# A change to a kernel

A Trainium2 kernel in raw Bass. Each change is traced through the code before it is run; then its result is given, and at the end why.

## The inputs

From the reference program:

~~~python
D_MODEL = 1024
BATCH = 1
SEQ = 256
DEPTH = 2
MOBA_HEADS = 8
HEAD_DIM = 64
MOBA_BLOCK = 256
MOBA_TOPK = 3
MOBA_Q_CHUNK = 16
MLA_HEADS = 8
MLA_Q_LORA = 384
MLA_KV_LORA = 256
MLA_NOPE = 64
MLA_ROPE = 32
MLA_V = 64
ROPE_THETA = 10000.0
DIFF_HEADS = 4
DIFF_QK = 64
DIFF_V = 2 * DIFF_QK
PLE_DIM = 256
Q_BLOCK = 128
NORM_EPS = 1e-5
NEG = -1e30
MOBA_W = MOBA_HEADS * HEAD_DIM
MLA_W = MLA_HEADS * MLA_V
DIFF_W = DIFF_HEADS * DIFF_V
DIFF_QK_W = DIFF_HEADS * 2 * DIFF_QK
IN_SIZES = (MOBA_W, MOBA_W, MOBA_W, MOBA_W,
            MLA_Q_LORA, MLA_KV_LORA, MLA_ROPE, MLA_W,
            DIFF_QK_W, DIFF_QK_W, DIFF_W, DIFF_W)
IN_WIDTH = sum(IN_SIZES)
N_BRANCH = 3
ALPHA = (2 * DEPTH) ** 0.25
BETA = (8 * DEPTH) ** -0.25
D_MIX = D_MODEL
GROUP_DIM = 64
W_A = D_MIX // 4
W_SSD = D_MIX // 2
W_CONF = D_MIX - W_A - W_SSD
A_CONV = 3
SSD_HEAD_DIM = 64
SSD_HEADS = W_SSD // SSD_HEAD_DIM
SSD_GROUPS = 2
SSD_STATE = 128
SSD_CONV = 4
SSD_CHUNK = 128
CONF_KERNEL = 31
def setup_inputs(seed=0):
    out = dict(first_inputs(seed))
    for name, value in second_inputs(seed + 1).items():
        if name != "x":
            out[name + "_2"] = value
    return out
def setup_inputs(seed=0):
    import zlib
    import numpy as np
    out = dict(_drawn_inputs(seed))
    spreads = {}
    factors = {'mla_q_norm_g': 8.0,
     'mla_kv_norm_g': 8.0,
     'diff_lambda': 2.862,
     'diff_subln_g': 8.0,
     'b_merge': 8.0,
     'conf_ln_g_2': 4.339,
     'conf_ln_b_2': 5.741,
     'norm_final_2': 8.107,
     'conv_ssd_b_2': 3.349,
     'ssd_norm_w_2': 3.432,
     'norm_ffn_2': 2.703}
    for name, (base, spread) in spreads.items():
        noise = np.random.default_rng([zlib.crc32(name.encode()), seed]).standard_normal(out[name].shape)
        drawn = base * np.exp(spread * noise) if base else spread * noise
        out[name] = __import__('jax').numpy.asarray(drawn.astype(out[name].dtype))
    for name, factor in factors.items():
        out[name] = (out[name] * factor).astype(out[name].dtype)
    return out
~~~

## The kernel

This version passes the check below. Parts that the changes do not touch are left out, as marked.

~~~python
from contextlib import ExitStack
import numpy as np
import concourse.bass as bass
from concourse import mybir
F32 = mybir.dt.float32
ACT = mybir.ActivationFunctionType
ALU = mybir.AluOpType
AX = mybir.AxisListType
P = 128
S = 256
TT = S // P
D = 1024
DT = D // P
LAYERS = 2
HEADS = 8
HD = 64
# ... lines 17 to 22 left out
EXPERTS = 8
TOP = 2
FFE = 3584
# ... lines 26 to 28 left out
SPLITS_E = 3
UNITS_E = 42
SLOT = 2048
# ... lines 32 to 41 left out
C_IDENT, C_DIST, C_MASK, C_TRI, C_MASKT, C_ROT, C_COS, C_SIN, C_LAM, C_DESC, C_IOTA, C_END = (
# ... lines 43 to 64 left out
    half = ROPE // 2
# ... lines 66 to 84 left out
    def at(self, turn, n):
        return turn * self.per + n
# ... lines 87 to 90 left out
        self.bank = [(own or {}).get(n, i % banks) for i, n in enumerate(self.names)]
# ... lines 92 to 108 left out
        before = [i for i in range(g) if self.bank[i] == self.bank[g]]
# ... lines 110 to 171 left out
def build_kernel(nc, a, out):
    ctx = ExitStack()
    with ctx:
# ... lines 175 to 180 left out
        def signal(name, per=0):
            return Signal(sem(name), per)
        bank = [ctx.enter_context(nc.psum_tensor(f"bank{i}", [P, 512], F32)) for i in range(8)]
# ... lines 184 to 190 left out
        xT = sb("xT", [P, DT, S])
# ... lines 192 to 194 left out
        sq = sb("sq", [P, DT, S])
# ... lines 196 to 198 left out
        ident = cst[:, C_IDENT:C_IDENT + P]
# ... lines 200 to 254 left out
        yeh = sb_r("result_e_high", [P, D], m0)
# ... lines 256 to 263 left out
        yel = (yel0, yel1)
# ... lines 265 to 273 left out
        over_n = m2.enter_context(nc.sbuf_tensor("over_n", [P, 4], mybir.dt.int32))
# ... lines 275 to 302 left out
        put = sb_r("put", [P, S], m2)
        hd = sb("hd", [P, 512], m2)
        hdTh = sb_r("hidden_turned_high", [P, 4, P], m2)
        hdTl = sb_r("hidden_turned_low", [P, 4, P], m2)
# ... lines 307 to 310 left out
        xgh, xgl = (xgh0, xgh1), (xgl0, xgl1)
        wlast = rs2[:, :, :].rearrange("p a s -> p (a s)")
        lsum = over[:, 3, :]
        ewh = sb_r("expert_weights_high", [P, SPLITS_E, SLOT], m2)
        ewl = sb_r("expert_weights_low", [P, SPLITS_E, SLOT], m2)
# ... lines 316 to 319 left out
        eh_done, el_done, e_used = (signal(n, UNITS_E) for n in (
# ... lines 321 to 373 left out
        def views(b, n=2):
            return bank[b][:, :].rearrange("p (t s) -> p t s", t=n)
# ... lines 376 to 402 left out
        HS = FFE // 512
# ... lines 404 to 411 left out
                return w_free.h, RING + kinds[:v + 1].count("plain")
            return lo_done.h, 2 * kinds[:v + 1].count("split")
        OVER = TOP * S // (P + 1)
        def source(name, layer, c0, cols, k):
# ... lines 416 to 423 stand in the diff
        G2 = Groups(ORDER2, full2, {"a": d2a, "v": d2v}, BANKS2)
        rt_full = signal("router_full")
        over_ready = signal("over_list_ready")
        def unit_used(eng, turn, m, s=0):
            eng.wait_ge(e_used.h, turn * UNITS_E + s * 6 + (m + 1))
        @block.sync
        def _(sp):
            sp.dma_start(cst[:, 0:P], a["cst"][:, 0:P]).then_inc(ident_in, 16)
            sp.dma_start(y[:, 0:DT, :].rearrange("p (t a) s -> p t (a s)", t=TT),
                         a["x"][0].rearrange("(t p) d -> p t d", p=P)).then_inc(x_in, 16)
            for layer in range(LAYERS):
                for u, (name, c0, cols, k) in enumerate(UNITS1[layer]):
                    sp.wait_ge(*slot_freed(layer * N_UNITS1 + u))
# ... lines 437 to 439 left out
                    sp.dma_start(unit_view(u % RING, cols, k), dram.rearrange("(k p) n -> p k n", p=P)).then_inc(
                        landed[u % RING].h, 16)
                    if layer == 0 and u == RING - 1:
                        sp.dma_start(cst[:, P:], a["cst"][:, P:]).then_inc(cst_in, 16)
            for u, unit in enumerate(units2):
                sp.wait_ge(*slot_freed(first_units + u))
                sp.dma_start(unit_view(u % RING, unit[3], unit[4]), source(*unit)).then_inc(
                    landed[u % RING].h, 16)
                if unit[0] == "w_out_2" and unit[2] == 512:
                    sp.wait_ge(full2.h, full2.at(unit[1], G2.index("z1") + 1))
                    sp.dma_start(wo3, source("w_out_2", unit[1], 768, 256, 8)).then_inc(wo3_in.h, 16)
            sp.dma_start(wr_flat, source("moe_router_2", 0, 0, 8, 8)).then_inc(router_in, 16)
            def load(turn, e, m, name, half, step, s=0):
# ... lines 453 to 459 left out
                if not (isinstance(turn, int) and turn * UNITS_E + m < RING_E):
                    sp.wait_ge(el_done.h, turn * UNITS_E + s * 6 + (m - RING_E + 1))
                sp.dma_start(view, dram.rearrange("o (k p) n -> p (o k) n", p=P)).then_inc(
                    landed_e[slot_e(m)].h, 16)
            def expert(turn, e, ahead=None, done=0):
                with sp.Fori(0, HS - 1 - done) as s:
                    for j, (name, half) in enumerate(STEP_E):
                        load(turn, e, 4 + 6 * done + j, name, half, s + (done if name == "moe_w_down_2" else done + 1), s)
                for j, (name, half) in enumerate(STEP_E):
                    if ahead is not None:
                        down = name == "moe_w_down_2"
                        load(turn, e if down else ahead, UNITS_E - 2 + j, name, half, HS - 1 if down else 0)
                if ahead is None:
                    for n in range(2):
                        load(turn, e, UNITS_E - 2 + n, "moe_w_down_2", 1 - n, HS - 1)
            FIRST_E = (("moe_w_gate_2", 0), ("moe_w_gate_2", 1), ("moe_w_up_2", 0), ("moe_w_up_2", 1))
            sp.wait_ge(full2.h, full2.at(1, G2.index("ab") + 1))
            for m in range(3):
                load(0, 0, m, *FIRST_E[m], 0)
            sp.wait_ge(full2.h, full2.at(1, G2.index("wo0") + 1))
            load(0, 0, 3, *FIRST_E[3], 0)
            sp.wait_ge(full2.h, full2.at(1, G2.index("wo1") + 1))
            load(0, 0, 4, "moe_w_gate_2", 0, 1)
            sp.wait_ge(full2.h, full2.at(1, G2.index("wo2") + 1))
# ... lines 484 to 486 left out
            expert(0, 0, 1, done=1)
            with sp.Fori(1, EXPERTS - 1) as e:
                expert(e, e, e + 1)
            expert(EXPERTS - 1, EXPERTS - 1)
            sp.wait_ge(over_ready.h, 1)
            n_over = sp.value_load(over_n[0:1, 0:1], min_val=0, max_val=OVER)
            with sp.Fori(0, OVER) as k:
                with sp.If(n_over > k):
                    e = sp.value_load(over_n[0:1, bass.ds(k + 1, 1)], min_val=0, max_val=EXPERTS - 1)
                    for m in range(4):
# ... lines 497 to 503 stand in the diff
        par2_in = signal("mixer_params_landed", 16)
        sq_ready, std_ready = signal("norm_squares", 4), signal("norm_std", 1)
        halved, diag_ready = signal("params_halved", 1), signal("conf_diagonals_ready", 1)
# ... lines 507 to 520 left out
        mo_t, mo_g, mo_h, hT_full, hT_high, hT_ready = (signal(n, HS) for n in (
# ... lines 522 to 525 left out
        put_full, put_ready = signal("gates_turned", 1), signal("gatesT_ready", 1)
        ye_high, ye_done = signal("result_e_high", 2), signal("result_e_out", 2)
        comb_full = signal("combine_full", 4)
        comb = signal("combined", 4)
# ... lines 530 to 533 left out
        last_sum, last_log, last_std, last_in = (
# ... lines 535 to 537 left out
        fin_full = signal("result_full")
        @block.tensor
        def _(pe):
            owed = [None]
            def mm(dst, w, x, start, stop, share=False):
                ins = pe.matmul(dst, w, x, start=start, stop=stop, skip_group_check=share)
                if owed[0]:
                    ins.then_inc(owed[0].h, 1)
                    owed[0] = None
                return ins
            def split_project(b, slot, lo_at, x, count):
                wh, wl = (w[:, slot, :].rearrange("p (k n) -> p k n", n=S) for w in (whi, wlo))
                for t in range(2):
                    pe.wait_ge(lo_done.h, lo_at + t)
                    cols = slice(t * P, (t + 1) * P)
# ... lines 553 to 557 left out
            def split_project_first(b, slot, lo_at, x, count, wait_high, wait_low):
                wh, wl = (w[:, slot, :].rearrange("p (k n) -> p k n", n=S) for w in (whi, wlo))
                pe.wait_ge(lo_done.h, lo_at + 1)
                for kk in range(DT):
                    if kk % 2 == 0:
                        wait_high(kk // 2)
                    for t in range(2):
                        cols = slice(t * P, (t + 1) * P)
# ... lines 566 to 575 left out
            def split_half(b, half, slot, lo_at, x, count):
                wh, wl = (w[:, slot, :].rearrange("p (k n) -> p k n", n=512) for w in (whi, wlo))
                pe.wait_ge(lo_done.h, lo_at + half)
                for t in range(2):
                    cols = slice(half * S + t * P, half * S + (t + 1) * P)
# ... lines 581 to 588 left out
            def split_values(b, slot, lo_at, x, count):
                wh, wl = (w[:, slot, :].rearrange("p (k n) -> p k n", n=S) for w in (whi, wlo))
# ... lines 591 to 612 left out
            def layer_body(layer):
# ... lines 614 to 646 left out
                def scores(n):
# ... lines 648 to 660 left out
                    def qk(m):
# ... lines 662 to 664 left out
                        part = slice(HD * (m % 2), HD * (m % 2) + HD)
# ... lines 666 to 983 left out
            def down(slot, lo_at, h_at, x):
                wh, wl = (w[:, slot, :].rearrange("p (k n) -> p k n", n=D) for w in (whi, wlo))
                for half in range(2):
# ... lines 987 to 989 left out
                    for t in range(half, DT, 2):
                        cols = slice(t * P, (t + 1) * P)
                        for kk in range(2):
                            mm(views(4 + t // 2)[:, half, :], wh[:, kk, cols], hfh[:, x, kk, :], False, False, share=True)
                            mm(views(4 + t // 2)[:, half, :], wh[:, kk, cols], hfl[:, x, kk, :], False, False, share=True)
                            ins = mm(views(4 + t // 2)[:, half, :], wl[:, kk, cols], hfh[:, x, kk, :], False, False,
                                     share=True)
# ... lines 997 to 1048 left out
            def gather(pair, part, buf, banks=(6, 7)):
                if part == 0:
                    pe.wait_ge(picked.h, picked.at(pair, 2))
                for n, b in enumerate(banks):
                    for kk in range(2):
                        k = 4 * part + 2 * n + kk
                        for t in range(TT):
                            cols = slice(k * P, (k + 1) * P)
# ... lines 1057 to 1060 left out
            def turn_places(turn, pair, buf, half):
                pe.wait_ge(picked.h, picked.at(pair, half + 1))
                pe.wait_ge(gates_in.h, gates_in.at(pair, half + 1))
                slots = slice(half * P, half * P + P)
                for t in range(TT):
                    pe.transpose(bank[5][:, t * P:(t + 1) * P], pick[:, buf, t, slots].bitcast(F32), ident)
                for t in range(TT):
                    ins = mm(bank[5][:, S:S + 2], pick[:, buf, t, slots].bitcast(F32), gsel[:, buf, t, :], t == 0,
                             t == TT - 1)
                ins.then_inc(put_full.h, 1)
            def combine(turn, js, banks):
                for j, b in zip(js, banks):
                    for t in range(2):
                        part = 2 * j + t
# ... lines 1075 to 1078 left out
            def x_of(side):
                buf, half = side
                slots = slice(half * P, half * P + P)
                return xgh[buf][:, :, slots], xgl[buf][:, :, slots]
            def project_e(turn, m, half, b, side, s=0):
                wh, wl = (w[:, m % SPLITS_E, :].rearrange("p (k n) -> p k n", n=512) for w in (ewh, ewl))
                pe.wait_ge(eh_done.h, turn * UNITS_E + s * 6 + (m + 1))
                xh_e, xl_e = x_of(side)
                for kk in range(4):
                    k = 4 * half + kk
                    mm(bank[b][:, :], xh_e[:, k, :], wh[:, kk, :], k == 0, False)
                    mm(bank[b][:, :], xl_e[:, k, :], wh[:, kk, :], False, False)
                pe.wait_ge(el_done.h, turn * UNITS_E + s * 6 + (m + 1))
                for kk in range(4):
                    k = 4 * half + kk
                    ins = mm(bank[b][:, :], xh_e[:, k, :], wl[:, kk, :], False, k == DT - 1)
                ins.then_inc(e_used.h, 1)
            def down_e(turn, m, half, s=0, first=False):
                wh, wl = (w[:, m % SPLITS_E, :].rearrange("p (k n) -> p k n", n=D) for w in (ewh, ewl))
                pe.wait_ge(eh_done.h, turn * UNITS_E + s * 6 + (m + 1))
                for kk in range(2):
                    for n in range(2):
                        cols = slice(n * 512, n * 512 + 512)
                        mm(bank[3 + n][:, :], hdTh[:, 2 * half + kk, :], wh[:, kk, cols], first and kk == 0, False,
                           share=True)
                        mm(bank[3 + n][:, :], hdTl[:, 2 * half + kk, :], wh[:, kk, cols], False, False, share=True)
                pe.wait_ge(el_done.h, turn * UNITS_E + s * 6 + (m + 1))
                for kk in range(2):
                    for n in range(2):
# ... lines 1108 to 1113 stand in the diff
                    ins = pe.transpose(bank[2][:, c * P:(c + 1) * P], hd[:, c * P:(c + 1) * P], ident)
                ins.then_inc(hT_full.h, 1)
            def first_step(turn, pair, side):
                gather(pair, 0, side[0])
                gather(pair, 1, side[0], (4, 5))
                pe.wait_ge(xgl_ready.h, xgl_ready.at(pair, 4))
                for m in range(4):
                    project_e(turn, m, m % 2, m // 2, side)
            def middle_step(turn, side, s):
                pe.wait_ge(mo_g.h, turn * HS + s + 2)
# ... lines 1124 to 1127 left out
                pe.wait_ge(hT_ready.h, turn * HS + s + 2)
# ... lines 1129 to 1131 left out
            def expert(turn, pair, side, before=None, following=None, ahead=None):
                pe.wait_ge(mo_g.h, turn * HS + 1)
# ... lines 1134 to 1136 left out
                if before is not None:
                    pe.wait_ge(ye_done.h, ye_done.at(turn, 0))
                    pe.wait_ge(put_ready.h, put_ready.at(turn, 0))
                    combine(before, (0, 1, 2), (5, 6, 7))
                project_e(turn, 6, 0, 1, side)
                pe.wait_ge(hT_ready.h, turn * HS + 1)
                down_e(turn, 7, 1, first=True)
                project_e(turn, 8, 1, 1, side)
                if before is not None:
                    pe.wait_ge(comb.h, comb.at(before, 1))
                    combine(before, (3,), (5,))
                down_e(turn, 9, 0)
                if ahead is not None:
                    if before is not None:
                        pe.wait_ge(comb.h, comb.at(before, 3))
                    gather(ahead, 0, ahead % 2)
                if ahead is not None:
# ... lines 1154 to 1165 stand in the diff
                    project_e(turn, 40, 0, 0, following)
                    turn_hidden(turn, HS - 1)
                    project_e(turn, 41, 1, 0, following)
                    project_e(turn, 42, 0, 1, following)
                    pe.wait_ge(hT_ready.h, turn * HS + HS)
                    down_e(turn, 43, 1)
# ... lines 1172 to 1181 stand in the diff
                pe.wait_ge(ye_done.h, ye_done.at(turn, 1))
                combine(turn, (0, 1), (5, 6))
                pe.wait_ge(ye_done.h, ye_done.at(turn, 2))
                combine(turn, (2, 3), (7, 0))
            first_step(0, 0, (0, 0))
            pe.wait_ge(over_ready.h, 1)
            n_over = pe.value_load(over_n[0:1, 0:1], min_val=0, max_val=OVER)
            for e in range(EXPERTS):
                at = [((n // 2) % 2, n % 2) for n in (e, e + 1)]
                expert(e, e // 2, at[0], e - 1 if e else None, at[1] if e + 1 < EXPERTS else None,
                       e // 2 + 1 if e % 2 and e + 1 < EXPERTS else None)
            with pe.Fori(0, OVER) as k:
                with pe.If(n_over > k):
                    finish(k + (EXPERTS - 1))
# ... lines 1196 to 1209 stand in the diff
                return nc.scalar.activation(dst, src, func, **kw)
            def copy(dst, src, scale=1.0):
                return nc.scalar.activation(dst, src, ACT.Copy, scale=scale)
            def split(slot, landed_at, q_slot, free, halves=(0, 1), width=P):
                act.wait_ge(landed[slot].h, landed_at)
                for t in halves:
                    if free:
                        free(t)
                    copy(half_of(whi[:, q_slot, :], t, width), half_of(ring[:, slot, :], t, width)).then_inc(
# ... lines 1219 to 1239 left out
            def drain(layer, name, dst, scale=1.0, rows=slice(0, P)):
                b = G1.wait_full(act, layer, name)
                copy(dst, views(b)[rows], scale).then_inc(dr_a.h, 1)
            def drain_ple(layer, j):
                drain(layer, f"pl{j}", pleT[:, 2 * j:2 * j + 2, :])
            def inv_std(dst, src, e, log, at_log):
                fn(dst, src, ACT.Ln, bias=eps[:, e:e + 1]).then_inc(log, 1)
# ... lines 1247 to 1250 left out
            for b in range(4):
                act.wait_ge(x0_full, b + 1)
                copy(xT[:, 2 * b:2 * b + 2, :], views(4 + b)).then_inc(x_ready.h, 2)
# ... lines 1254 to 1257 left out
            def layer_body(layer):
                def exps(n):
                    act.wait_ge(sc_max.h, sc_max.at(layer, n + 1))
                    for m in range(4):
                        fn(sc[:, m, 0:S], sc[:, m, 0:S], ACT.Exp, bias=nmax[:, m:m + 1],
                           accum_out=psum_[:, m:m + 1])
                        ins = fn(sc[:, m, S:384], sc[:, m, S:384], ACT.Exp, bias=nmax[:, 4 + m:5 + m],
                                 accum_out=psum_[:, 4 + m:5 + m])
# ... lines 1266 to 1285 left out
                def branch_high(n, c):
                    part = slice(4 * c, 4 * c + 4)
# ... lines 1288 to 1302 left out
                scale = HD ** -0.5
# ... lines 1304 to 1436 left out
                ahead = layer + 1 < LAYERS
# ... lines 1438 to 1584 left out
            def gate(step, half, b):
                act.wait_ge(ff_full.h, step)
                fn(ta[:, half], views(b), ACT.Tanh, scale=0.5).then_inc(ff_t.h, 1)
# ... lines 1588 to 1620 left out
            def high(turn, m, s=0):
                act.wait_ge(landed_e[slot_e(m)].h, turn * (16 * UNITS_E // RING_E) + s * 16 + 16 * (m // RING_E + 1))
                if not (isinstance(turn, int) and turn * UNITS_E + m < SPLITS_E):
                    unit_used(act, turn, m - SPLITS_E, s)
                copy(ewh[:, m % SPLITS_E, :], ring_e[:, slot_e(m), :]).then_inc(eh_done.h, 1)
# ... lines 1626 to 1628 left out
            fn(lg[:, :, 6, 0:1], lg[:, :, 5, 0:1], ACT.Exp).then_inc(rt_exp.h, 1)
            act.wait_ge(htok_full.h, 4)
            for n in range(4):
                copy(htokh[:, n // 2, (n % 2) * 512:(n % 2) * 512 + 512], bank[4 + n][:, :]).then_inc(htok_ready.h, 1)
            def gathered(pair, part, buf, banks=(6, 7)):
                for n, b in enumerate(banks):
                    act.wait_ge(xg_full.h, xg_full.at(pair, 2 * part + n + 1))
                    k = 4 * part + 2 * n
                    copy(xgh[buf][:, k:k + 2, :], views(b)).then_inc(xg_ready.h, 1)
# ... lines 1638 to 1650 stand in the diff
                act.wait_ge(put_full.h, put_full.at(turn, 1))
                if before is not None:
                    act.wait_ge(ye_done.h, ye_done.at(turn, 0))
                copy(gcol[:, 0:1], bank[5][:, S + half:S + half + 1])
                copy(put[:, :], bank[5][:, 0:S]).then_inc(put_ready.h, 1)
# ... lines 1656 to 1659 left out
                    high(turn, m)
            def middle_step(turn, s):
                turned(turn, s + 1)
                high(turn, 13, s)
# ... lines 1664 to 1670 stand in the diff
                high(turn, 7)
                tanh(turn, 1, 5)
                for m in range(8, 13):
                    high(turn, m)
                if ahead is not None:
                    gathered(ahead, 0, ahead % 2)
                if ahead is not None:
                    middle_step(turn, 0)
                    gathered(ahead, 1, ahead % 2)
                with act.Fori(0 if ahead is None else 1, HS - 3 if last else HS - 1) as s:
                    middle_step(turn, s)
                if not last:
                    places(turn, half, before)
                if last:
                    turned(turn, HS - 2)
                    high(turn, 37)
# ... lines 1687 to 1694 stand in the diff
            gathered_first(0)
            first_step(0)
            act.wait_ge(over_ready.h, 1)
# ... lines 1698 to 1718 stand in the diff
                act.wait_ge(last_sum.h, t + 1)
                fn(lsum[:, 3 * t + 1:3 * t + 2], lsum[:, 3 * t:3 * t + 1], ACT.Identity, scale=1.0 / D,
                   bias=eps[:, 0:1]).then_inc(last_bias.h, 1)
            for t in range(TT):
                squares(1, t, 2)
                act.wait_ge(last_sum.h, TT + t + 1)
                act.wait_ge(last_bias.h, TT)
                fn(lsum[:, 3 * t:3 * t + 1], lsum[:, 3 * t + 2:3 * t + 3], ACT.Ln, scale=1.0 / D,
# ... lines 1727 to 1732 stand in the diff
            def tt_(dst, x, z, op):
                return nc.vector.tensor_tensor(dst, x, z, op)
            def ts(dst, x, s1, s2=None, op0=ALU.mult, op1=None):
                if op1 is None:
                    return nc.vector.tensor_scalar(dst, x, s1, None, op0)
                return nc.vector.tensor_scalar(dst, x, s1, s2, op0, op1)
            def stt(dst, x, s1, z, op0, op1):
                return nc.vector.scalar_tensor_tensor(out=dst, in0=x, scalar=s1, in1=z, op0=op0, op1=op1)
# ... lines 1741 to 1745 left out
            def layer_body(layer):
# ... lines 1747 to 1785 left out
                def branch_low(n, c):
                    part = slice(4 * c, 4 * c + 4)
                    dve.wait_ge(y_high.h, y_high.at(layer, n))
                    tt_(yl[:, part, :], y[:, part, :], yh[:, part, :].bitcast(F32), ALU.subtract).then_inc(y_split.h, 1)
                def pair_low(dst, b, high, ready, done, j):
                    pair = slice(2 * j, 2 * j + 2)
                    dve.wait_ge(ready.h, ready.at(layer, j + 1))
                    tt_(dst[:, pair, :], views(b), high[:, pair, :].bitcast(F32), ALU.subtract).then_inc(done.h, 1)
                def x_low(i):
                    dve.wait_ge(xh_ready.h, xh_ready.at(layer, i + 1))
                    pair = slice(2 * i, 2 * i + 2)
# ... lines 1797 to 1827 left out
                def rope(name, dst, j):
# ... lines 1829 to 1834 left out
                    turned = rot[r, j % 2, 0:n * S].rearrange("p (t s) -> p t s", t=n)
# ... lines 1836 to 1898 left out
                for j in range(4):
                    pair = slice(2 * j, 2 * j + 2)
# ... lines 1901 to 1908 left out
            def low_part(k, n):
                dve.wait_ge(hh_ready.h, hh_ready.at(k, n + 1))
                pair = slice(2 * n, 2 * n + 2)
# ... lines 1912 to 2120 left out
            def gate_up(step, half, b):
# ... lines 2122 to 2125 left out
                stt(hf[:, half], tb[:, half], 0.5, views(b + 1), ALU.mult, ALU.mult).then_inc(ff_raw.h, 1)
# ... lines 2127 to 2129 left out
                tt_(hfl[:, half], hf[:, half], hfh[:, half].bitcast(F32), ALU.subtract).then_inc(ff_h.h, 1)
# ... lines 2131 to 2143 left out
            def low(turn, m, s=0):
                dve.wait_ge(eh_done.h, turn * UNITS_E + s * 6 + (m + 1))
                tt_(ewl[:, m % SPLITS_E, :], ring_e[:, slot_e(m), :], ewh[:, m % SPLITS_E, :].bitcast(F32),
                    ALU.subtract).then_inc(el_done.h, 1)
# ... lines 2148 to 2161 left out
            tt_(lg[:, :, 5, 0:1], lg[:, :, 4, 1:2], lg[:, :, 4, 0:1], ALU.subtract).then_inc(rt_top.h, 1)
            tt_(chosen[:, :, :], lg[:, :, 1, :], lg[:, :, 3, :], ALU.add).then_inc(rt_mask.h, 1)
            for n in range(4):
                dve.wait_ge(htok_ready.h, n + 1)
                part = slice((n % 2) * 512, (n % 2) * 512 + 512)
                tt_(htokl[:, n // 2, part], bank[4 + n][:, :], htokh[:, n // 2, part].bitcast(F32), ALU.subtract).then_inc(
# ... lines 2168 to 2173 left out
            def pick_slots(buf, half, where, e):
                tt_(pick[:, buf, :, half * P:half * P + P], slots, where[:, :, bass.ds(e, 1)].broadcast_to([P, TT, P]),
                    ALU.is_equal).then_inc(picked.h, 1)
            def pick_gates(buf, half, e):
                nc.vector.tensor_copy(gsel[:, buf, :, half:half + 1], gmat[:, :, bass.ds(e, 1)]).then_inc(gates_in.h, 1)
            def silu_gate(turn, q):
                dve.wait_ge(mo_t.h, turn * HS + (q + 1))
                stt(tb[:, 0], ta[:, 0], 1.0, views(0), ALU.add, ALU.mult).then_inc(mo_g.h, 1)
            def times_up(turn, q, m, s=0):
# ... lines 2183 to 2191 stand in the diff
                    k = slice(4 * part + 2 * n, 4 * part + 2 * n + 2)
                    tt_(xgl[buf][:, k, :], views(b), xgh[buf][:, k, :].bitcast(F32), ALU.subtract).then_inc(
                        xgl_ready.h, 1)
            def result_low(turn):
                for n in range(2):
                    dve.wait_ge(ye_high.h, ye_high.at(turn, n + 1))
                    stt(yel[n][:, :], bank[3 + n][:, :], gcol[:, 0:1], yeh[:, n * 512:n * 512 + 512].bitcast(F32),
                        ALU.mult, ALU.subtract).then_inc(ye_done.h, 1)
            def add_result(turn, j, b):
                dve.wait_ge(comb_full.h, comb_full.at(turn, j + 1))
                tt_(xT[:, 2 * j:2 * j + 2, :], xT[:, 2 * j:2 * j + 2, :], views(b), ALU.add).then_inc(comb.h, 1)
            def first_step(turn):
# ... lines 2204 to 2207 left out
                times_up(turn, 0, 3)
                low(turn, 6)
            def middle_step(turn, s):
                turned_low(turn, s + 1)
                low(turn, 13, s)
                silu_gate(turn, s + 2)
                low(turn, 14, s)
                low(turn, 15, s)
                low(turn, 16, s)
# ... lines 2217 to 2223 stand in the diff
                low(turn, 7)
                silu_gate(turn, 1)
                low(turn, 8)
                if before is not None:
                    for j in range(3):
                        add_result(before, j, 5 + j)
                low(turn, 9)
                if ahead is not None:
                    for half in range(2):
                        pick_slots(ahead % 2, half, place, 2 * ahead + half)
                low(turn, 10)
                times_up(turn, 1, 8)
                low(turn, 11)
                if before is not None:
                    add_result(before, 3, 5)
                low(turn, 12)
                if ahead is not None:
                    gathered_low(ahead, 0, ahead % 2)
                    for half in range(2):
                        pick_gates(ahead % 2, half, 2 * ahead + half)
                    middle_step(turn, 0)
                    gathered_low(ahead, 1, ahead % 2)
                with dve.Fori(0 if ahead is None else 1, HS - 3 if last else HS - 1) as s:
                    middle_step(turn, s)
                if last:
                    turned_low(turn, HS - 2)
                    low(turn, 37)
# ... lines 2251 to 2260 stand in the diff
                    add_result(turn, j, b)
            for half in range(2):
                pick_slots(0, half, place, half)
            low(0, 2)
            dve.wait_ge(rt_exp.h, 1)
            link(ts(lg[:, :, 7, 2:3], lg[:, :, 6, 0:1], 1.0, None, ALU.add))
# ... lines 2267 to 2276 left out
            ts(place2[:, :, :], place[:, :, :], -float(P), None, ALU.add)
            link(nc.vector.tensor_reduce(over[:, 2, 0:1], over[:, 0, :], AX.X, ALU.add))
            link(tt_(over[:, 0, :], over[:, 0, :], cst[:, C_DESC:C_DESC + 8], ALU.mult))
            for k in range(OVER):
                link(nc.vector.tensor_reduce(over[:, 1, 0:1], over[:, 0, :], AX.X, ALU.max))
                link(ts(over[:, 2, k + 1:k + 2], over[:, 1, 0:1], -1.0, float(EXPERTS), ALU.mult, ALU.add))
                link(stt(over[:, 0, :], over[:, 0, :], over[:, 1, 0:1], over[:, 0, :], ALU.is_lt, ALU.mult))
            ts(over_n[:, :], over[:, 2, 0:4], float(EXPERTS - 1), None, ALU.min).then_inc(over_ready.h, 1)
            first_step(0)
# ... lines 2286 to 2292 stand in the diff
                    finish(k + (EXPERTS - 1))
                    e = dve.value_load(over_n[0:1, bass.ds(k + 1, 1)], min_val=0, max_val=EXPERTS - 1)
                    turn2 = k + EXPERTS
                    for half in range(2):
                        pick_slots(0, half, place2, e)
                        pick_gates(0, half, e)
                    for m in range(3):
                        low(turn2, m)
                    gathered_low(k + PAIRS, 0, 0)
                    gathered_low(k + PAIRS, 1, 0, (4, 5))
# ... lines 2303 to 2316 stand in the diff
            nc.gpsimd.memset(eps[:, 1:2], 1e-6).then_inc(eps_set, 1)
            nc.gpsimd.memset(eps[:, 2:3], 4e-5).then_inc(eps_set, 1)
            nc.gpsimd.memset(ones[:, 0], 1.0 / D).then_inc(ones_set, 1)
            nc.gpsimd.memset(ones[:, 1], 1.0 / Q_LORA).then_inc(ones_set, 1)
# ... lines 2321 to 2325 left out
            def low(slot, q_slot, hi_at, width=P):
                for t in range(2):
                    pool.wait_ge(hi_done.h, hi_at + t)
                    nc.gpsimd.tensor_tensor(half_of(wlo[:, q_slot, :], t, width), half_of(ring[:, slot, :], t, width),
                                            half_of(whi[:, q_slot, :], t, width).bitcast(F32), ALU.subtract).then_inc(
# ... lines 2331 to 2372 left out
            for i in range(7):
                n = 1 << i
                pool.dma_start(wlast[n:2 * n, :], wlast[0:n, :]).then_inc(last_in.h, 16)
# ... lines 2376 to 2382 left out
def kernel(**inputs):
# ... lines 2384 to 2394 left out
    last = np.broadcast_to(v["norm_final_2"][None], (LAYERS, D))
# ... lines 2396 to 2409 left out
~~~

## The check

Each version is built for the chip and then run in the instruction-level simulator with its race detector on. The run must end, and the outputs must be finite and agree with the reference within bounds. A version can fail by a data race, a semaphore race, a deadlock, NaN or inf, wrong values, a read of memory that it has not written, or a refusal by the build. The simulator fills memory that was never written with NaN and refuses most reads of bytes that still belong to an earlier tile. The race detector takes semaphore waits and drains, with what follows from them, as order. Queue order serves between TensorE's matmuls and transposes, except in the row-tile case below; on another engine it does not order a compute instruction's write after an earlier compute instruction's read, whatever the distance. It also counts as data races, when nothing orders them, two engines on one PSUM bank and 32-partition quadrant, reads included; two matmuls from different row tiles of one tiling mode into one bank and quadrant; and two Pool instructions in which different Q7 cores both read or both write the same 16 partitions, the cores being counted from each operand's start partition. A wait on an engine's compute instruction covers its earlier compute instructions. Most reads of SBUF or PSUM bytes last written under another tensor's name are refused, padding included.

## Change 1, to the kernel above

~~~diff
--- before.py
+++ after.py
@@ -416,8 +416,13 @@
             if name in ("ffn_w_down_2",):
                 return a[name][layer, c0:c0 + k * P, :].rearrange("(k p) n -> p k n", p=P)
             return a[name][layer, 0:k * P, c0:c0 + cols].rearrange("(k p) n -> p k n", p=P)
+        X_BANKS = (0, 6, 1, 7)
+        def end_turned(buf):
+            return tuple(w[1 - buf][:, 0:2, :].rearrange("p a (c n) -> p (a c) n", n=P) for w in (xgh, xgl))
         block = ctx.enter_context(nc.Block())
         out_full, out_done = signal("out_rows_ready"), sem("out_written")
+        out_last = signal("last_out_row_ready")
+        half_down, weighted = signal("last_down_first_half"), signal("result_weighted")
         full2 = signal("group2_full", len(ORDER2))
         d2a = signal("drained2_by_scalar", sum(o == "a" for _, o in ORDER2))
         d2v = signal("drained2_by_vector", sum(o == "v" for _, o in ORDER2))
@@ -497,7 +502,10 @@
                         load(k + EXPERTS, e, m, *FIRST_E[m], 0)
                     expert(k + EXPERTS, e)
             for n in range(4):
-                sp.wait_ge(out_full.h, n + 1)
+                if n < 3:
+                    sp.wait_ge(out_full.h, n + 1)
+                else:
+                    sp.wait_ge(out_last.h, 1)
                 sp.dma_start(out[0, n // 2 * P:(n // 2 + 1) * P, n % 2 * 512:n % 2 * 512 + 512],
                              h[:, 2 * n:2 * n + 2, :].rearrange("p a s -> p (a s)")).then_inc(out_done, 16)
             sp.wait_ge(out_done, 16 * 4)
@@ -1108,6 +1116,48 @@
                         ins = mm(bank[3 + n][:, :], hdTh[:, 2 * half + kk, :], wl[:, kk, n * 512:n * 512 + 512],
                                  False, False, share=True)
                 ins.then_inc(e_used.h, 1)
+            def down_across(turn, m, half, between, s=0):
+                wh, wl = (w[:, m % SPLITS_E, :].rearrange("p (k n) -> p k n", n=D) for w in (ewh, ewl))
+                pe.wait_ge(eh_done.h, turn * UNITS_E + s * 6 + (m + 1))
+                for kk in range(2):
+                    for n in range(2):
+                        cols = slice(n * 512, n * 512 + 512)
+                        mm(bank[3 + n][:, :], hdTh[:, 2 * half + kk, :], wh[:, kk, cols], False, False, share=True)
+                        mm(bank[3 + n][:, :], hdTl[:, 2 * half + kk, :], wh[:, kk, cols], False, False, share=True)
+                between()
+                pe.wait_ge(el_done.h, turn * UNITS_E + s * 6 + (m + 1))
+                for kk in range(2):
+                    for n in range(2):
+                        ins = mm(bank[3 + n][:, :], hdTh[:, 2 * half + kk, :], wl[:, kk, n * 512:n * 512 + 512],
+                                 False, False, share=True)
+                ins.then_inc(e_used.h, 1)
+            def down_end(turn, m, half, turned, by_columns):
+                th, tl = turned
+                wh, wl = (w[:, m % SPLITS_E, :].rearrange("p (k n) -> p k n", n=D) for w in (ewh, ewl))
+                pe.wait_ge(eh_done.h, turn * UNITS_E + (m + 1))
+                if not by_columns:
+                    for kk in range(2):
+                        for n in range(2):
+                            cols = slice(n * 512, n * 512 + 512)
+                            mm(bank[3 + n][:, :], th[:, 2 * half + kk, :], wh[:, kk, cols], False, False, share=True)
+                            mm(bank[3 + n][:, :], tl[:, 2 * half + kk, :], wh[:, kk, cols], False, False, share=True)
+                    pe.wait_ge(el_done.h, turn * UNITS_E + (m + 1))
+                    for kk in range(2):
+                        for n in range(2):
+                            ins = mm(bank[3 + n][:, :], th[:, 2 * half + kk, :], wl[:, kk, n * 512:n * 512 + 512],
+                                     False, False, share=True)
+                    ins.then_inc(e_used.h, 1)
+                    return
+                for n in range(2):
+                    cols = slice(n * 512, n * 512 + 512)
+                    for kk in range(2):
+                        mm(bank[3 + n][:, :], th[:, 2 * half + kk, :], wh[:, kk, cols], False, False, share=True)
+                        mm(bank[3 + n][:, :], tl[:, 2 * half + kk, :], wh[:, kk, cols], False, False, share=True)
+                    if n == 0:
+                        pe.wait_ge(el_done.h, turn * UNITS_E + (m + 1))
+                    for kk in range(2):
+                        ins = mm(bank[3 + n][:, :], th[:, 2 * half + kk, :], wl[:, kk, cols], False, False, share=True)
+                    ins.then_inc((half_down if n == 0 else e_used).h, 1)
             def turn_hidden(turn, q):
                 pe.wait_ge(mo_h.h, turn * HS + (q + 1))
                 for c in range(4):
@@ -1154,12 +1204,12 @@
                     middle_step(turn, side, 0)
                     pe.wait_ge(xgl_ready.h, xgl_ready.at(ahead, 2))
                     gather(ahead, 1, ahead % 2)
-                with pe.Fori(0 if ahead is None else 1, HS - 2) as s:
+                with pe.Fori(0 if ahead is None else 1, HS - 2 if following is not None else HS - 3) as s:
                     middle_step(turn, side, s)
-                if before is not None:
-                    pe.wait_ge(comb.h, comb.at(before, 4))
-                turn_places(turn, pair, *side)
                 if following is not None:
+                    if before is not None:
+                        pe.wait_ge(comb.h, comb.at(before, 4))
+                    turn_places(turn, pair, *side)
                     if ahead is not None:
                         pe.wait_ge(xgl_ready.h, xgl_ready.at(ahead, 4))
                     pe.wait_ge(mo_g.h, turn * HS + HS)
@@ -1172,10 +1222,21 @@
                     project_e(turn, 44, 1, 1, following)
                     down_e(turn, 45, 0)
                 else:
-                    turn_hidden(turn, HS - 1)
+                    pe.wait_ge(mo_g.h, turn * HS + HS - 1)
+                    project_e(turn, 34, 0, 0, side)
+                    turn_hidden(turn, HS - 2)
+                    project_e(turn, 35, 1, 0, side)
+                    project_e(turn, 36, 0, 1, side)
+                    pe.wait_ge(hT_ready.h, turn * HS + HS - 1)
+                    down_e(turn, 37, 1)
+                    project_e(turn, 38, 1, 1, side)
+                    down_across(turn, 39, 0, lambda: turn_hidden(turn, HS - 1))
+                    if before is not None:
+                        pe.wait_ge(comb.h, comb.at(before, 4))
+                    turn_places(turn, pair, *side)
                     pe.wait_ge(hT_ready.h, turn * HS + HS)
-                    down_e(turn, 40, 1)
-                    down_e(turn, 41, 0)
+                    down_end(turn, 40, 1, end_turned(side[0]), False)
+                    down_end(turn, 41, 0, end_turned(side[0]), True)
             def finish(turn):
                 pe.wait_ge(comb.h, comb.at(turn, 0))
                 pe.wait_ge(put_ready.h, put_ready.at(turn, 1))
@@ -1196,14 +1257,23 @@
                     pe.wait_ge(comb.h, comb.at(k + EXPERTS, 0))
                     first_step(k + EXPERTS, k + PAIRS, (0, 0))
                     expert(k + EXPERTS, k + PAIRS, (0, 0))
-            finish(n_over + (EXPERTS - 1))
+            last_turn = n_over + (EXPERTS - 1)
+            pe.wait_ge(comb.h, comb.at(last_turn, 0))
             for half in range(2):
-                pe.wait_ge(comb.h, comb.at(n_over + (EXPERTS - 1), 2 * half + 2))
                 for t in range(TT):
                     for kk in range(4):
-                        ins = pe.transpose(bank[1 + 2 * half + t][:, kk * P:(kk + 1) * P],
-                                           xT[:, 4 * half + kk, t * P:(t + 1) * P], ident)
-                    ins.then_inc(fin_full.h, 1)
+                        pe.matmul(bank[X_BANKS[2 * half + t]][:, kk * P:(kk + 1) * P],
+                                  xT[:, 4 * half + kk, t * P:(t + 1) * P], ident, start=kk == 0, stop=False,
+                                  is_transpose=True, skip_group_check=True)
+            pe.wait_ge(put_ready.h, put_ready.at(last_turn, 1))
+            for half in range(2):
+                pe.wait_ge(ye_done.h, ye_done.at(last_turn, half + 1))
+                for t in range(TT):
+                    b = X_BANKS[2 * half + t]
+                    mm(bank[b][:, :], put[:, t * P:(t + 1) * P], yeh[:, half * 512:half * 512 + 512], False, False,
+                       share=True)
+                    mm(bank[b][:, :], put[:, t * P:(t + 1) * P], yel[half][:, :], False, True, share=True).then_inc(
+                        fin_full.h, 1)
         @block.scalar
         def _(act):
             def fn(dst, src, func, **kw):
@@ -1638,13 +1708,16 @@
             def tanh(turn, q, m, s=0):
                 unit_used(act, turn, m, s)
                 fn(ta[:, 0], views(0), ACT.Tanh, scale=0.5).then_inc(mo_t.h, 1)
-            def turned(turn, q):
+            def turned(turn, q, to=hdTh[:, :, :]):
                 act.wait_ge(hT_full.h, turn * HS + (q + 1))
-                copy(hdTh[:, :, :], views(2, 4)).then_inc(hT_high.h, 1)
-            def result(turn, m):
-                unit_used(act, turn, m)
+                copy(to, views(2, 4)).then_inc(hT_high.h, 1)
+            def result(turn, m, ends=None):
                 act.wait_ge(put_ready.h, put_ready.at(turn, 1))
                 for n in range(2):
+                    if ends is not None and n == 0:
+                        act.wait_ge(half_down.h, ends)
+                    else:
+                        unit_used(act, turn, m)
                     fn(yeh[:, n * 512:n * 512 + 512], bank[3 + n][:, :], ACT.Identity, scale=gcol[:, 0:1]).then_inc(
                         ye_high.h, 1)
             def places(turn, half, before):
@@ -1664,7 +1737,7 @@
                 tanh(turn, s + 2, 11, s)
                 for m in range(14, 19):
                     high(turn, m, s)
-            def expert(turn, half, before=None, last=False, ahead=None):
+            def expert(turn, half, before=None, last=False, ahead=None, buf=0):
                 if before is not None:
                     result(before, UNITS_E + 3)
                 turned(turn, 0)
@@ -1687,8 +1760,8 @@
                     tanh(turn, HS - 1, 35)
                     for m in range(38, UNITS_E):
                         high(turn, m)
+                    turned(turn, HS - 1, end_turned(buf)[0])
                     places(turn, half, before)
-                    turned(turn, HS - 1)
             def gathered_first(pair):
                 gathered(pair, 0, 0)
                 gathered(pair, 1, 0, (4, 5))
@@ -1698,21 +1771,21 @@
             n_over = act.value_load(over_n[0:1, 0:1], min_val=0, max_val=OVER)
             for e in range(EXPERTS):
                 expert(e, e % 2, e - 1 if e else None, e + 1 == EXPERTS,
-                       e // 2 + 1 if e % 2 and e + 1 < EXPERTS else None)
+                       e // 2 + 1 if e % 2 and e + 1 < EXPERTS else None, (e // 2) % 2)
             with act.Fori(0, OVER) as k:
                 with act.If(n_over > k):
-                    result(k + (EXPERTS - 1), UNITS_E - 1)
+                    result(k + (EXPERTS - 1), UNITS_E - 1, k + 1)
                     for m in range(3):
                         high(k + EXPERTS, m)
                     gathered_first(k + PAIRS)
                     first_step(k + EXPERTS)
                     expert(k + EXPERTS, 0, last=True)
-            result(n_over + (EXPERTS - 1), UNITS_E - 1)
+            result(n_over + (EXPERTS - 1), UNITS_E - 1, n_over + 1)
             act.preload_act_table_set(LOG_EXP)
             def squares(half, t, to):
                 n = 2 * half + t
                 act.wait_ge(fin_full.h, n + 1)
-                fn(sq[:, 2 * n:2 * n + 2, :], views(1 + n), ACT.Square, accum_out=lsum[:, 3 * t + to:3 * t + to + 1]).then_inc(
+                fn(sq[:, 2 * n:2 * n + 2, :], views(X_BANKS[n]), ACT.Square, accum_out=lsum[:, 3 * t + to:3 * t + to + 1]).then_inc(
                     last_sum.h, 1)
             for t in range(TT):
                 squares(0, t, 0)
@@ -1727,6 +1800,9 @@
                    bias=lsum[:, 3 * t + 1:3 * t + 2]).then_inc(last_log.h, 1)
                 act.wait_ge(last_log.h, t + 1)
                 fn(lsum[:, 3 * t:3 * t + 1], lsum[:, 3 * t:3 * t + 1], ACT.Exp, scale=-0.5).then_inc(last_std.h, 1)
+            act.wait_ge(last_std.h, TT)
+            act.wait_ge(weighted.h, 4)
+            fn(h[:, 6:8, :], h[:, 6:8, :], ACT.Copy, scale=lsum[:, 3:4]).then_inc(out_last.h, 1)
         @block.vector
         def _(dve):
             link_at = [0, 0]
@@ -2183,9 +2259,9 @@
                 dve.wait_ge(mo_g.h, turn * HS + (q + 1))
                 unit_used(dve, turn, m, s)
                 tt_(hd[:, :], tb[:, 0].rearrange("p t s -> p (t s)"), bank[1][:, :], ALU.mult).then_inc(mo_h.h, 1)
-            def turned_low(turn, q):
+            def turned_low(turn, q, to=(hdTh[:, :, :], hdTl[:, :, :])):
                 dve.wait_ge(hT_high.h, turn * HS + (q + 1))
-                tt_(hdTl[:, :, :], views(2, 4), hdTh[:, :, :].bitcast(F32), ALU.subtract).then_inc(hT_ready.h, 1)
+                tt_(to[1], views(2, 4), to[0].bitcast(F32), ALU.subtract).then_inc(hT_ready.h, 1)
             def gathered_low(pair, part, buf, banks=(6, 7)):
                 for n, b in enumerate(banks):
                     dve.wait_ge(xg_ready.h, xg_ready.at(pair, 2 * part + n + 1))
@@ -2217,7 +2293,7 @@
                 times_up(turn, s + 2, 14, s)
                 low(turn, 17, s)
                 low(turn, 18, s)
-            def expert(turn, before=None, last=False, ahead=None):
+            def expert(turn, before=None, last=False, ahead=None, buf=0):
                 if before is not None:
                     result_low(before)
                 turned_low(turn, 0)
@@ -2251,10 +2327,10 @@
                     silu_gate(turn, HS - 1)
                     low(turn, 38)
                     low(turn, 39)
+                    times_up(turn, HS - 1, 38)
                     low(turn, 40)
-                    times_up(turn, HS - 1, 38)
+                    turned_low(turn, HS - 1, end_turned(buf))
                     low(turn, 41)
-                    turned_low(turn, HS - 1)
             def finish(turn):
                 dve.wait_ge(comb.h, comb.at(turn, 0))
                 for j, b in enumerate((5, 6, 7, 0)):
@@ -2286,7 +2362,8 @@
             dve.wait_ge(over_ready.h, 1)
             n_over = dve.value_load(over_n[0:1, 0:1], min_val=0, max_val=OVER)
             for e in range(EXPERTS):
-                expert(e, e - 1 if e else None, e + 1 == EXPERTS, e // 2 + 1 if e % 2 and e + 1 < EXPERTS else None)
+                expert(e, e - 1 if e else None, e + 1 == EXPERTS, e // 2 + 1 if e % 2 and e + 1 < EXPERTS else None,
+                       (e // 2) % 2)
             with dve.Fori(0, OVER) as k:
                 with dve.If(n_over > k):
                     result_low(k + (EXPERTS - 1))
@@ -2303,14 +2380,18 @@
                     first_step(turn2)
                     expert(turn2, last=True)
             result_low(n_over + (EXPERTS - 1))
-            finish(n_over + (EXPERTS - 1))
             dve.wait_ge(last_in.h, 16 * 7)
-            for t in range(TT):
-                dve.wait_ge(last_std.h, t + 1)
-                for half in range(2):
+            for half in range(2):
+                for t in range(TT):
                     n = 2 * t + half
-                    stt(h[:, 2 * n:2 * n + 2, :].rearrange("p a s -> p (a s)"), bank[1 + 2 * half + t][:, :], lsum[:, 3 * t:3 * t + 1],
-                        wlast[:, half * 512:half * 512 + 512], ALU.mult, ALU.mult).then_inc(out_full.h, 1)
+                    dve.wait_ge(last_sum.h, 2 * half + t + 1)
+                    tt_(h[:, 2 * n:2 * n + 2, :].rearrange("p a s -> p (a s)"), bank[X_BANKS[2 * half + t]][:, :],
+                        wlast[:, half * 512:half * 512 + 512], ALU.mult).then_inc(weighted.h, 1)
+            dve.wait_ge(weighted.h, 4)
+            for n in range(3):
+                dve.wait_ge(last_std.h, n // 2 + 1)
+                part = h[:, 2 * n:2 * n + 2, :].rearrange("p a s -> p (a s)")
+                ts(part, part, lsum[:, 3 * (n // 2):3 * (n // 2) + 1]).then_inc(out_full.h, 1)
         @block.gpsimd
         def _(pool):
             nc.gpsimd.memset(eps[:, 0:1], 1e-5).then_inc(eps_set, 1)
~~~

### Trace

1. Hunks in order.
   - Set-up: `X_BANKS = (0, 6, 1, 7)`, `end_turned(buf)` as views of `xgh/xgl[1-buf][:, 0:2, :]`, and signals `out_last`, `half_down`, `weighted`.
   - Sync: the fourth output row waits on `out_last`.
   - Tensor: `down_across` and `down_end` are added. `expert` ends with the s=HS-3 step unrolled. The final `finish` becomes transposes into banks 0, 6, 1, 7 plus direct accumulation of the result.
   - Scalar: `turned` gets a target, `result` gets an early wait, `places` moves after the last `turned`, squares read `X_BANKS`, and one scaled row goes into `h`.
   - Vector: `times_up(…38)` precedes `low(40)`, the last `turned_low` precedes `low(41)`, and the final combine is replaced by weighting in two passes.

2. Shape of `end_turned`. `xgh[buf][:, k:k+2, :]` takes `views(b)`, so two k-rows hold 512 columns. `(c n)` with n=128 gives [128, 4, 128], which equals `views(2, 4)`. The bytes are written and read under the same tensor. The two halves used by `down_end`, `2*half+kk` = 0..3, are all written.

3. Unrolled step, HS=7. The loop's bound falls from 5 to 4, so s=4 is dropped. Scalar and Vector use units 11+6s, 13+6s and 14+6s: 35, 37, 38 at s=4. The new text has projects 34, 35, 36, 38 and downs 37, 39, with `mo_g` 6, `turn_hidden(…5)` and `hT_ready` 6. Scalar still runs `turned(turn, HS - 2)`, `high(37)`, `tanh(…35)`. Unit numbering is contiguous up to 40, 41.

4. Could the new order deadlock? Tensor in unit 39 stops in `turn_hidden(…6)` for `mo_h` 7. That comes from `times_up(turn, HS - 1, 38)`, which needs `e_used` 39, given by `project_e(…38)` just before. Ahead of it on Vector are `low(38)` and `low(39)`. They need `high(39)`, which waits for unit 36, already used. After the transposes Tensor waits `el_done` 40, which is `low(39)`, already issued. Scalar passes `high(40)` (unit 37) and `high(41)` (unit 38), then `turned`, then `places`. Tensor's matching order is transposes, then `turn_places`. Vector's `low(40)` needs only `high(40)`. No cycle results.

5. Hidden buffers. `hd` is rewritten after `e_used` 39, hence after the transposes of step 5. Bank 2 is rewritten after `hT_ready` 6, which covers both of its readers. The last turned copy does not touch `hdTh`, which unit 39 may still be reading.

6. Does the target overlap live `xgh`? Turn 7 has side (1,1), so the target is buffer 0, last read for experts 4 and 5 on Tensor. The Scalar write waits `hT_full`, which covers those reads. Overflow turn 8 uses buffer 0 and targets buffer 1, whose readers were turn 7's projects. Its gather rewrites buffer 0 after turn 7's `down_end`, and `gathered` waits `xg_full` from a later Tensor matmul. Scalar and Vector pass `(e // 2) % 2`, which is 1 at e=7, and 0 by default in overflow. All three engines agree.

7. `half_down`. One increment comes per ending turn: turn 7 gives 1, turn 8+k gives k+2. `result(k+7, …, k+1)` and the final `n_over + 1` match. Bank 3 is then read while Tensor writes only bank 4. Bank 4 waits `unit_used(turn, 41)`. `yeh` was last read by `combine` of the preceding turn, earlier on Tensor.

8. `turn_places` moved. Bank 5 is rewritten after `comb.at(before, 4)`. With no `before`, the `first_step` readers of bank 5 are covered by `xgl_ready` 4. `put` is written after `put_full`, beyond the old combine. For an overflow turn `gcol`'s old Vector reader is covered through Tensor's `ye_done` waits in `finish`.

9. Final transposes. Is `xT` complete? `comb.at(last_turn, 0)` is 28 with no overflow, so turn 6 has been added. Bank 0 was read by tanh and `silu_gate`, and bank 1 by `times_up`; `mo_h` covers these. Banks 6 and 7 were read by `add_result`, covered by `comb`, or by the overflow gather, covered by `xgl_ready`. No conflict is left.

10. Do later matmuls add onto the transposes? kk=0 has start and clears the bank's bits. kk=1..3 find clear bits and overwrite. The Trainium skill's PSUM page says an fp32 transpose, unlike a bf16 one, did set the bits on its outputs, so all 512 columns are marked. The matmuls with start False then accumulate. Operands: `put[:, t*P…]` is [slot, token] and `yeh` is [slot, 512], giving [token, 512], the transposed block's layout. `yel[half]` is the low part. `ye_done` half+1 covers both, and `put_ready` covers `put`.

11. Norm. `fin_full` counts 1..4 in the order half, t; `squares` uses n=2*half+t with `X_BANKS[n]`. `last_sum` rises in that same order, so Vector's wait `2*half+t+1` places its bank read after Scalar's. Vector takes one PSUM input. The remaining later Tensor writes go to other banks.

12. `h`. Rows n=2t+half are all weighted before `weighted` 4. Vector scales 0, 1 (column 0) and 2 (column 3) after `last_std` n//2+1; Scalar scales h[6:8] with column 3 after `last_std` 2 and `weighted` 4. Sync waits `out_full` 1..3 and then `out_last` 1. Earlier Vector reads of `h` are covered through `last_sum`, `fin_full` and `ye_done`. Norm scale and weight commute, so values hold.

13. Legality. `ACT.Copy` with a [P,1] scale is new; the printed kernel uses Identity for such a scale. The Trainium skill gives ACTIVATE pointer scales generally, and puts copy in every table set. The direct `is_transpose=True` matmul has fp32 data, fp32 identity and fp32 output. Three more semaphores are taken; the full count is in left-out lines.

14. Weighing: no race, missing increment or wrong index was found. The riskiest new access is the accumulation onto transposed data in banks 0, 6, 1, 7. It is closed by `start=kk == 0` with the fp32 bit-setting, and by `pe.wait_ge(comb.h, comb.at(last_turn, 0))`. What doubt remains is on builder acceptance of the two new instruction forms. The forecast is a pass.

Verdict before the run: it passes the check (chance of passing: 82 in 100).

### Result

The version passed the check. It also gave the right result on a Trainium2 chip.

## Why change 1 passed

A near version failed with a data race:

~~~text
PsumBankConflict: PSUM bank conflict (core 0): Activation READ(bank0) and the earlier DVE READ(bank0) both use PSUM bank 0, partitions 0-31, and nothing orders them: the earlier instruction is DVE instruction #1412 and engine Activation is only synchronized with DVE instructions through #1410.
Prior Instruction I-17481 : DVE TensorTensor wait:S[result_full]>=1 out=[dt.float32@h_set:[[2048, 128], [1, 512]]] in=[dt.float32@bank0_set:[[512, 128], [1, 512]], dt.float32@rs2_set:[[1024, 128], [1, 512]]] op=AluOpType.mult  update:S[result_weighted]++1
[cut]
~~~

From that version to this one:

~~~diff
--- before.py
+++ after.py
@@ -1263,6 +1263,7 @@
                 for t in range(TT):
                     for kk in range(4):
-                        pe.transpose(bank[X_BANKS[2 * half + t]][:, kk * P:(kk + 1) * P],
-                                     xT[:, 4 * half + kk, t * P:(t + 1) * P], ident)
+                        pe.matmul(bank[X_BANKS[2 * half + t]][:, kk * P:(kk + 1) * P],
+                                  xT[:, 4 * half + kk, t * P:(t + 1) * P], ident, start=kk == 0, stop=False,
+                                  is_transpose=True, skip_group_check=True)
             pe.wait_ge(put_ready.h, put_ready.at(last_turn, 1))
             for half in range(2):
@@ -2384,5 +2385,5 @@
                 for t in range(TT):
                     n = 2 * t + half
-                    dve.wait_ge(fin_full.h, 2 * half + t + 1)
+                    dve.wait_ge(last_sum.h, 2 * half + t + 1)
                     tt_(h[:, 2 * n:2 * n + 2, :].rearrange("p a s -> p (a s)"), bank[X_BANKS[2 * half + t]][:, :],
                         wlast[:, half * 512:half * 512 + 512], ALU.mult).then_inc(weighted.h, 1)
~~~

The easiest break was in the final weighting, where Scalar and Vector both read the same four finished banks. `squares` reads `views(X_BANKS[n])` after `fin_full`, and Vector's `tt_` multiplies the same bank by `wlast`. Two engines' reads of one bank and 32-partition quadrant need an order; the task's check counts them as a race, and the Trainium skill's PSUM page reports that Scalar and Vector reads collide on the chip.

The line that keeps it right is `dve.wait_ge(last_sum.h, 2 * half + t + 1)`. The squares run as (half 0, t 0), (0, 1), (1, 0), (1, 1), so `last_sum` counts 1 to 4 in exactly Vector's loop order over banks 0, 6, 1, 7. Each Vector read follows Scalar's read of that bank.

The near version waited `fin_full` with the same number. Its message names that Vector multiply: `wait:S[result_full]>=1`, inputs `bank0_set` and `rs2_set` (`wlast` is a view of `rs2`), update of `result_weighted`. The Scalar read of bank 0 is not printed in full; it is likely the first Square, which also waited only `fin_full` 1. Both engines were released together, and Scalar was synchronized with Vector only through #1410, short of #1412.

The trace in hindsight. The forecast was right. Step 11 decided it: it matched `last_sum`, 1 to 4, to Vector's `2*half+t+1` and so ordered the two readers of each bank, the exact point where the near version failed. Recounted: HS = 7 and units 35, 37, 38 at s = 4; `e_used` 39 and `el_done` 40 within the turn; `comb` 28 for turn 7 with no overflow; `half_down` 1, then k+2. Step 14 ranked the accumulation onto the transposes as riskier; the printed failure lay at step 11's reads instead. The diff between the versions also rewrites those transposes as matmuls with explicit flags, but that hunk adds no order between Scalar and Vector, and the printed message says nothing of the accumulation, so it neither confirms nor refutes that ranking. The pass settles step 13's doubts: the build accepts the `ACT.Copy` with a pointer scale, the direct transposing matmul and the added semaphores. Step 12's cover for earlier reads of `h` rested partly on left-out lines.

To carry over. When a change lets Scalar and Vector both read a PSUM bank that TensorE has just finished, check that one reader waits on the other's completion, in the same bank order. A shared wait on TensorE's signal releases both at once.
